# A change to a kernel

A Trainium2 kernel in raw Bass. Each change is traced through the code before it is run; then its result is given, and at the end why.

## The inputs

From the reference program:

~~~python
D_MODEL = 1024
BATCH = 1
SEQ = 512
DEPTH = 1
NSA_HEADS = 8
NSA_KV_GROUPS = 2
NSA_HPG = NSA_HEADS // NSA_KV_GROUPS
NSA_HEAD_DIM = 64
CMP_BLOCK = 32
CMP_STRIDE = 16
CMP_HIDDEN = 256
SLC_BLOCK = 64
SLC_COUNT = 16
WINDOW = 512
Q_BLOCK = 128
ROPE_THETA = 500000.0
ROPE_DIM = NSA_HEAD_DIM // 4
RET_HEADS = 4
RET_HEAD_DIM = 128
RET_CHUNK = 128
RET_ROT_BASE = 10000.0
MLP_HIDDEN = 4 * D_MODEL
NORM_EPS = 1e-6
NEG = -1e30
BIG = 1e30
NSA_Q_W = NSA_HEADS * NSA_HEAD_DIM
NSA_KV_W = NSA_KV_GROUPS * NSA_HEAD_DIM
RET_W = RET_HEADS * RET_HEAD_DIM
IN_SIZES = (NSA_Q_W, NSA_KV_W, NSA_KV_W, NSA_KV_W, NSA_KV_W, NSA_KV_W, NSA_KV_W, 3 * NSA_HEADS,
            RET_W, RET_W, RET_W, RET_W, D_MODEL, D_MODEL)
IN_WIDTH = sum(IN_SIZES)
DEPTH_2 = 2
N_A_LAYERS = DEPTH_2 // 2
N_B_LAYERS = DEPTH_2 - N_A_LAYERS
MLSTM_HEADS = 8
MLSTM_QK_DIM = D_MODEL // 2 // MLSTM_HEADS
MLSTM_V_DIM = D_MODEL // MLSTM_HEADS
MLSTM_CHUNK = 64
MLSTM_IN = sum(MLSTM_SPLITS)
D_FF = 2816
def setup_inputs(seed=0):
    out = dict(first_inputs(seed))
    for name, value in second_inputs(seed + 1).items():
        if name != "x":
            out[name + "_2"] = value
    return out
def setup_inputs(seed=0):
    import zlib
    import numpy as np
    out = dict(_drawn_inputs(seed))
    spreads = {}
    factors = {'cmp_pos_k': 8.0}
    for name, (base, spread) in spreads.items():
        noise = np.random.default_rng([zlib.crc32(name.encode()), seed]).standard_normal(out[name].shape)
        drawn = base * np.exp(spread * noise) if base else spread * noise
        out[name] = __import__('jax').numpy.asarray(drawn.astype(out[name].dtype))
    for name, factor in factors.items():
        out[name] = (out[name] * factor).astype(out[name].dtype)
    return out
~~~

## The kernel

This version passes the check below. Parts that the changes do not touch are left out, as marked.

~~~python
from contextlib import ExitStack
import numpy as np
import concourse.bass as bass
from concourse import mybir
F32, F32R = mybir.dt.float32, mybir.dt.float32r
BF16, I32 = mybir.dt.bfloat16, mybir.dt.int32
ACT = mybir.ActivationFunctionType
ALU = mybir.AluOpType
AX_X = mybir.AxisListType.X
P = 128
S = 512
D = 1024
KT = D // P
TT = S // P
# ... lines 15 to 17 left out
NEG = -1e30
# ... lines 19 to 26 left out
MH, MK, MV = 8, 64, 128
FH, FD = 16, 64
# ... lines 29 to 40 left out
        self.sem = sem
        self.n = 0
def shape_constants():
# ... lines 44 to 67 left out
    at, off = {}, 0
    for k, v in c.items():
        at[k] = (off, off + v.shape[1])
# ... lines 71 to 88 left out
    f.update(mqk=(4, [(KT, 256)]), mg=(1, [(KT, 128)]), mv=(4, [(4, 512)]), mo=(4, [(4, 512)]), mout=(4, [(4, 512)]))
# ... lines 90 to 97 left out
def packed_weights(inputs):
# ... lines 99 to 108 left out
    def rows(name, a, start, groups):
# ... lines 110 to 148 left out
def build(nc, io, at):
    top = ExitStack()
    with top:
        def sb(ctx, name, shape, dt=F32):
            return ctx.enter_context(nc.sbuf_tensor(name, shape, dt))
        def tally(name):
            return Tally(top.enter_context(nc.semaphore(name)))
# ... lines 156 to 159 left out
        with ExitStack() as same:
            a_plain = sb(same, "a_plain", [P, KT, S])
        a_hi = sb(top, "a_hi", [P, KT, S], F32R)
        a_lo = sb(top, "a_lo", [P, KT, S], F32R)
# ... lines 164 to 166 left out
        ident_b = sb(top, "ident_b", [P, P], BF16)
        bias_b = sb(top, "bias_b", [P, P], BF16)
        work4 = sb(top, "work4", [P, 4, S])
        sq, y_part = ([work4[:, 2 * n + r, :] for r in range(2)] for n in range(2))
        with ExitStack() as same:
            gain_row = sb(same, "gain_row", [P, D])
        total = sb(top, "total", [P, S])
# ... lines 174 to 178 left out
        post_col = sb(top, "post_col", [P, TT])
        part_col = sb(top, "part_col", [P, TT])
        conv = sb(top, "conv", [P, 4, 88])
        sizes = (KT * S, KT * S, KT * S, TT * MH * (MV + 1))
        with ExitStack() as same:
            big = [sb(same, f"big{i}", [P, n]) for i, n in enumerate(sizes)]
# ... lines 185 to 191 stand in the diff
            fx_first = sb(same, "fx_first", [P, 4, S], F32R)
        with ExitStack() as same:
            sb(same, "shared_front", [P, 4096])
            pos_i = sb(same, "pos_i", [P, S], I32)
        shared = sb(top, "shared", [P, SHARED])
        neg_max, row_sum = ([sb(top, f"{n}{r}", [P, 4]) for r in range(3)] for n in ("neg_max", "row_sum"))
# ... lines 198 to 200 left out
        def big_tiles(i, first=0, tiles=KT, dt=F32):
            src = big[i] if dt == F32 else big_halves[i]
            return src[:, first * S:(first + tiles) * S].rearrange("p (k s) -> p k s", s=S)
        bank = [top.enter_context(nc.psum_tensor(f"bank{i}", [P, 512], F32)) for i in range(8)]
        def cst(name):
            return const[:, at[name][0]:at[name][1]]
        ident = cst("ident")
# ... lines 208 to 211 left out
        products_done, evacuated = tally("products_done"), tally("evacuated")
        rows_done, rows_out = tally("rows_done"), tally("rows_out")
        part_ready, part_used = tally("part_ready"), tally("part_used")
        gelu_ready, tapped = tally("gelu_ready"), tally("tapped")
        hid_ready, first_out = tally("hid_ready"), tally("first_out")
# ... lines 217 to 219 left out
        sums_ready, root_ready, inv_ready, spread_ready = (tally(n) for n in ("sums_ready", "root_ready", "inv_ready", "spread_ready"))
        halves_done, half_out = tally("halves_done"), tally("half_out")
        gains_in, weights_in = tally("gains_in"), tally("weights_in")
        positions_in, high_staged, den_ready = (tally(n) for n in ("positions_in", "high_staged", "den_ready"))
        scaled, updated, split_hi_done, split_lo_done = (tally(n) for n in ("scaled", "updated", "split_hi_done", "split_lo_done"))
        turned, turned_out, turned_hi = tally("turned"), tally("turned_out"), tally("turned_hi")
        keys_staged = tally("keys_staged")
        staged, scores_ready, max_ready, probs_ready = (tally(n) for n in ("staged", "scores_ready", "max_ready", "probs_ready"))
        probs_turned, probs_copied, out_ready, out_done = (tally(n) for n in ("probs_turned", "probs_copied", "out_ready", "out_done"))
        bias_row_in = [tally(f"bias_row_in{r}") for r in range(2)]
        bias_row_used = tally("bias_row_used")
        logits_ready = tally("logits_ready")
# ... lines 232 to 237 stand in the diff
        gain_row_in, y_taken, y_squared, y_gained, post_rooted = (tally(n) for n in ("gain_row_in", "y_taken", "y_squared", "y_gained", "post_rooted"))
        x_updated, pre_rooted, x_normed, rows_turned, plain_kept = (tally(n) for n in ("x_updated", "pre_rooted", "x_normed", "rows_turned", "plain_kept"))
        x_turned, x_copied = tally("x_turned"), tally("x_copied")
        stored = tally("stored")
        LEAD = 32
        led = [products_done, evacuated, rows_done, rows_out, part_ready, part_used, hi_ready, lo_ready, scores_ready,
               max_ready, probs_ready, probs_turned, probs_copied, out_ready, out_done, staged, keys_staged, bias_row_used,
               logits_ready, gap_ready, decay_ready, head_gated, weighted, gelu_ready, tapped, hid_ready,
# ... lines 246 to 248 left out
        third_w = [a_lo[:, 4 * n:4 * n + 4, :].rearrange("p k s -> p (k s)") for n in range(2)]
# ... lines 250 to 282 left out
        def hi_part(act, spec, nxt, b, q, m, half=None):
# ... lines 284 to 303 left out
            act.activation(dst[0][:, cols], raw[slot][:, cols], ACT.Copy).then_inc(hi_half_ready.sem if half == 0 else hi_ready.sem, 1)
        def lo_part(dve, spec, nxt, b, q, m, half=None):
# ... lines 306 to 316 left out
            if (nxt if beyond else spec).stacked:
                w, src = (x[:, 0:n].rearrange("p (k c) -> p k c", c=P)[:, :, P // 2:P] for x in (dst[0], raw[slot]))
                dve.tensor_tensor(w, src, w.bitcast(F32), ALU.subtract).then_inc(lo_ready.sem, 1)
# ... lines 320 to 329 left out
        def finish(spec):
# ... lines 331 to 336 left out
        def none(eng, b, slot, m):
# ... lines 338 to 402 left out
        def dense(name, chunks, early_dve=none, late_dve=none, early_act=none, late_act=none, tile_ready=None,
# ... lines 404 to 541 left out
        def dense_rows(name, evac_dve=None, evac_act=None, late_dve=none, late_act=none, between=None, xs=None, tile_ready=None):
# ... lines 543 to 546 left out
            def rows(fn):
# ... lines 548 to 553 left out
                            eng.wait_ge(rows_done.sem, m["rows"] + g * (TT - 1) + t + 1)
# ... lines 555 to 592 left out
        a_tiles = [(a_hi[:, k, :], a_lo[:, k, :]) for k in range(KT)]
        def two_chunks(xs):
            return [[[(k * 256 + c * P, x) for k, x in enumerate(xs)] for c in range(2)]]
# ... lines 596 to 660 left out
        def add_and_split(vec, also=None):
# ... lines 662 to 700 left out
            def count():
# ... lines 702 to 719 left out
        def rows_post(name, y, post, xs, ready, low_bank, add, pre, ahead_act=next_weights, ahead_dve=next_weights,
# ... lines 721 to 839 left out
            def high_pair(act, pair):
                for i, k in enumerate(order):
# ... lines 842 to 845 left out
                    act.activation(a_hi[:, k, 2 * P * pair:2 * P * (pair + 1)], turn_banks[k // 2][:, cols], ACT.Copy,
                                   scale=pre(k)).then_inc(split_hi_done.sem, 1)
# ... lines 848 to 1001 left out
        def first_tiles():
# ... lines 1003 to 1007 left out
            b_pool = pool_step.n
            def sync(sp):
                sp.dma_start(gains[:, :], io["gains"]).then_inc(gains_in.sem, 16)
                n = SLOT // 2
                def tile(k):
                    sp.dma_start(xT[:, k, :], io["x_tiles"][:, k, :]).then_inc(x_in[k].sem, 16)
# ... lines 1014 to 1021 left out
                sp.dma_start(const[:, :], io["const"]).then_inc(inputs_in[1].sem, 16)
                sp.dma_start(conv[:, :, :], io["conv"]).then_inc(inputs_in[3].sem, 16)
            def gpsimd(pool):
                pool.memset(ident_b[:, :], 0.0).then_inc(warm_ready.sem, 1)
                for t in led:
                    pool.sem_inc(t.sem, LEAD)
                pool.memset(mean_of[:, :], 1.0 / D).then_inc(pool_step.sem, 1)
                pool.memset(warm[:, :], 1.0).then_inc(pool_step.sem, 1)
                pool.memset(one[:, :], 1.0).then_inc(pool_step.sem, 1)
            def ahead_act(act, second_block):
                act.dma_start(xT[:, 0, :], io["x_tiles"][:, 0, :]).then_inc(x_in[0].sem, 16)
                act.wait_ge(pool_step.sem, b_pool + 3)
# ... lines 1034 to 1038 left out
                def square(k):
# ... lines 1040 to 1042 left out
                    act.activation(sq[k % 2][:, :], xT[:, k, :], ACT.Square).then_inc(squared.sem, 1)
                def high_half(b, half):
                    act.wait_ge(((first_half_in, raw_loaded[0]), (second_half_in, raw_loaded[1]))[b][half].sem, 16)
                    cols = columns_of(SLOT, half)
                    act.activation(w_hi[b][:, cols], raw[b][:, cols], ACT.Copy).then_inc((hi_half_ready, hi_ready)[half].sem, 1)
# ... lines 1048 to 1065 left out
            def ahead_dve(dve, second_block):
# ... lines 1067 to 1071 left out
                def low_half(b, half):
                    dve.wait_ge((hi_half_ready, hi_ready)[half].sem, (0, LEAD)[half] + b + 1)
                    cols = columns_of(SLOT, half)
                    dve.tensor_tensor(w_lo[b][:, cols], raw[b][:, cols], w_hi[b][:, cols].bitcast(F32),
                                      ALU.subtract).then_inc((lo_half_ready, lo_ready)[half].sem, 1)
# ... lines 1077 to 1088 left out
                low_half(1, 0)
                low_half(1, 1)
                for k in range(3, KT):
                    total_of(k)
                second_block(None, 2)
                dve.wait_ge(inputs_in[1].sem, 16)
# ... lines 1095 to 1100 stand in the diff
                pe.wait_ge(warm_ready.sem, 1)
                for n in range(WARM):
                    pe.matmul(bank[7][:, 0:P], ident_b[:, :], ident_b[:, :], start=True, stop=True)
            def end_of_first(pe):
                pe.wait_ge(pool_step.sem, b_pool + 3)
                total_mean(b_sum, KT)(pe)
# ... lines 1107 to 1119 left out
        def scaled_to(dst, scale=1.0):
            def early(dve, b, slot, m):
# ... lines 1122 to 1128 left out
                ins.then_inc(evacuated.sem, 1)
            return early
        def copy_to(dst):
            def early(dve, b, slot, m):
# ... lines 1133 to 1135 left out
                ins.then_inc(evacuated.sem, 1)
            return early
        def add_to(dst):
            def early(dve, b, slot, m):
# ... lines 1140 to 1143 left out
                ins.then_inc(evacuated.sem, 1)
            return early
        def scaled_by(dst, scale):
            def early(dve, b, slot, m):
                dve.wait_ge(products_done.sem, m["prod"] + b + 1)
                for c in range(2):
                    ins = dve.tensor_scalar(dst[:, bass.ds(b * 2 + c, 1), :], bank[2 * slot + c][:, None, :], scale, None, ALU.mult)
                ins.then_inc(evacuated.sem, 1)
            return early
        def positions_load(pos_i):
            def sync(sp):
                sp.dma_start(pos_i[:, :], io["positions"][0:1, :].broadcast_to([P, S])).then_inc(positions_in.sem, 16)
            return {"sync": sync}
        def rope_tables(work, pos_i, freq, cos, sin):
            ang, turns, rest = work
            a0 = at["angles"][0]
            b_a, b_d = tables_act.n, tables_dve.n
            def dve_part(dve):
                dve.wait_ge(positions_in.sem, 16)
                if b_a:
                    dve.wait_ge(tables_act.sem, b_a)
# ... lines 1165 to 1177 left out
                dve.wait_ge(tables_dve.sem, b_d + 1)
# ... lines 1179 to 1181 left out
            def act_part(act):
                act.wait_ge(tables_dve.sem, b_d + 1)
                act.activation(sin[:, :], rest[:, :], ACT.Sin).then_inc(tables_act.sem, 1)
                act.wait_ge(tables_dve.sem, b_d + 2)
                act.activation(cos[:, :], turns[:, :], ACT.Sin).then_inc(tables_act.sem, 1)
                act.wait_ge(tables_act.sem, b_a + 1)
                act.activation(sin[:, :], sin[:, :], ACT.Copy, scale=const[:, a0 + freq + 1:a0 + freq + 2]).then_inc(tables_act.sem, 1)
            tables_act.n += 3
            tables_dve.n += 2
            return dve_part, act_part
        def rotate(dve, x, swapped_x, cos, sin):
            like = list(x.shape)
            dve.tensor_tensor(x, x, cos[:, None, :].broadcast_to(like), ALU.mult)
# ... lines 1195 to 1201 stand in the diff
            probs_t = [lent[0:2], lent[2:4]]
            def turned_keys(p, e, j):
                return probs_t[p][e][:, j, j * P:S] if j < 3 else probs_t[p][e][:, 1, 0:P]
            score_bank, turn_bank, out_bank = bank[0:4], bank[4:6], (bank[7], bank[6])
            b_st, b_s, b_m, b_p, b_hi = staged.n, scores_ready.n, max_ready.n, probs_ready.n, high_staged.n
            b_n, b_t, b_c, b_o, b_d = weighted.n, probs_turned.n, probs_copied.n, out_ready.n, out_done.n
            b_e, b_ro, b_cd = free
            heads = [slice(64 * e, 64 * e + 64) for e in range(2)]
            held = [space(n) for n in range(pairs)]
            once = 2 if static else 0
            each = 1 if static else 2
# ... lines 1213 to 1217 left out
            def members(u):
                return [(i, (i + 1) * P, at) for i, at in GROUPS[u % G]]
            def parts_until(u):
                return 2 * (TT * (u // G) + sum(len(x) for x in GROUPS[:u % G]))
            def prob(u, e):
                return probs[2 * (u % 3) + e]
            def column(x, u, r, e):
                return x[u % 3][:, 2 * r + e:2 * r + e + 1]
# ... lines 1226 to 1228 left out
            def last_of(u):
                return u is not None and u % G == G - 1
            def tensor(pe):
                def score(u):
                    n = u // G
                    q, k = held[n]
                    out = [score_bank[2 * (u % 2) + e] for e in range(2)]
                    if u < 2:
                        pe.wait_ge(evacuated.sem, b_e - 1 + u)
# ... lines 1238 to 1255 stand in the diff
                        pe.wait_ge(rows_out.sem, b_ro)
                        pe.wait_ge(cmp_dve.sem, b_cd)
                    pe.wait_ge(weighted.sem, b_n + parts_until(u + 1))
                    for e in range(2):
                        if u >= 1:
                            pe.wait_ge(probs_copied.sem, b_c + 2 * u + e - 1)
                        for i, w, at in members(u):
                            for j in range(at, at + w, P):
                                last = pe.transpose(turn_bank[e][:, j:j + P], prob(u, e)[:, j:j + P], ident)
                        last.then_inc(probs_turned.sem, 1)
                def values(u):
                    n, p = u // G, u // G % 2
                    pe.wait_ge(probs_copied.sem, b_c + 2 * u + 2)
                    if n >= 2:
                        pe.wait_ge(out_done.sem, b_d + (n // 2 if together else n - 1))
                    out = out_bank[0 if together else p]
                    vals = v_of(n)
                    for j in range(TT):
                        for e in range(2):
                            rows = slice(64 * e, 64 * e + 64)
# ... lines 1276 to 1287 left out
            def stage_low(dve, n):
                for r, (st, src) in enumerate(stagings(n)):
                    dve.wait_ge(high_staged.sem, b_hi + once + n * each + r + 1)
                    dve.tensor_tensor(st[1], src, st[0].bitcast(F32), ALU.subtract).then_inc(staged.sem, 1)
            def begin_dve(dve):
                if static:
                    for p in range(2):
                        k = held[p][1]
                        dve.wait_ge(high_staged.sem, b_hi + p + 1)
                        dve.tensor_tensor(k[1], k_of(p), k[0].bitcast(F32), ALU.subtract).then_inc(staged.sem, 1)
# ... lines 1298 to 1310 stand in the diff
                    dve.wait_ge(probs_ready.sem, b_p + parts_until(u + 1))
                    dve.reciprocal(row_sum[u % 3][:, 0:count], row_sum[u % 3][:, 0:count])
                    dve.drain()
                    for r, (i, w, at) in enumerate(members(u)):
                        for e in range(2):
                            x, scale = prob(u, e)[:, at:at + w], column(row_sum, u, r, e)
                            if factor is None:
                                ins = dve.tensor_scalar(x, x, scale, None, ALU.mult)
                            else:
                                ins = dve.tensor_scalar(x, x, scale, factor(n, e, i), ALU.mult, ALU.mult)
                            ins.then_inc(weighted.sem, 1)
                def take(u):
# ... lines 1323 to 1328 left out
                    finish(dve, n, out_bank[0 if together else p]).then_inc(out_done.sem, 1)
# ... lines 1330 to 1339 left out
            def stage_high(act, n):
                if n == 1:
                    act.wait_ge(evacuated.sem, b_e)
                elif n >= 2:
                    act.wait_ge(scores_ready.sem, b_s + G * (n - 1))
                for st, src in stagings(n):
                    act.activation(st[0], src, ACT.Copy).then_inc(high_staged.sem, 1)
            def begin_act(act):
                if static:
                    for p in range(2):
                        act.activation(held[p][1][0], k_of(p), ACT.Copy).then_inc(high_staged.sem, 1)
                stage_high(act, 0)
# ... lines 1352 to 1363 stand in the diff
                    if n >= 2:
                        act.wait_ge(out_ready.sem, b_o + n - 1)
                    for e in range(2):
                        act.wait_ge(probs_turned.sem, b_t + 2 * u + e + 1)
                        for i, w, at in members(u):
                            if i == 3:
                                act.activation(turned_keys(p, e, 3), turn_bank[e][:, 3 * P:4 * P], ACT.Copy)
                            m = min(i + 1, 3)
                            last = act.activation(probs_t[p][e][:, 0:m, i * P:(i + 1) * P],
                                                  turn_bank[e][:, at:at + m * P].rearrange("p (j t) -> p j t", t=P), ACT.Copy)
# ... lines 1374 to 1398 left out
        def first_projections(o, vg, gate, tables, first_attention):
# ... lines 1400 to 1411 left out
            b_pool = pool_step.n
            def clear(pool):
                pool.memset(work4[:, 2:4, :], 0.0).then_inc(pool_step.sem, 1)
                pool.memset(o[:, 0:3, :], 0.0).then_inc(pool_step.sem, 1)
                pool.memset(v_blk[:, :, :, :], 0.0).then_inc(pool_step.sem, 1)
# ... lines 1417 to 1422 left out
            def swaps(pool):
                pool.wait_ge(pool_step.sem, b_pool + 3)
                pool.wait_ge(evacuated.sem, e_q + 2)
                partners(pool, 1, q_swapped[:, :, :], qk[:, 0:4, :])
                pool.wait_ge(tables_act.sem, 3)
                pool.memset(blk[:, :, :, :, NC:CB], 0.0).then_inc(pool_step.sem, 1)
                pool.wait_ge(evacuated.sem, e_q + 4)
                partners(pool, 2, k_swapped[:, 1:3, :], qk[:, 6:8, :])
            def first_swap(act, b, slot, m):
                if b == 0:
                    act.wait_ge(pool_step.sem, b_pool + 3)
                    act.wait_ge(evacuated.sem, e_q + 3)
# ... lines 1435 to 1452 left out
            def halves_swapped(pe):
                pe.wait_ge(evacuated.sem, e_q + 3)
                pe.wait_ge(rotated.sem, b_rot + 1)
                pe.matmul(bank[0][:, :], cst("swap_ret"), qk[:, 4, :], start=True, stop=True)
                pe.matmul(bank[1][:, :], cst("swap_ret"), qk[:, 5, :], start=True, stop=True).then_inc(cmp_pe.sem, 1)
            def hidden(pe):
                pe.wait_ge(evacuated.sem, e_q + 4)
                pe.wait_ge(pool_step.sem, b_pool + 4)
                lag = 6
                for n in range(CB // 2 + lag):
                    for s, j in ((0, n), (1, n - lag)):
                        if j == 0:
                            pe.wait_ge(inputs_in[1 + s].sem, b_in[1 + s] + 16)
                            pe.wait_ge(cmp_dve.sem, d0 + s + 1)
# ... lines 1467 to 1532 left out
            def softmax(dve):
# ... lines 1534 to 1543 left out
                for g in range(KV):
# ... lines 1545 to 1553 left out
                    dve.tensor_tensor(sc[:, g, :, :, :], sc[:, g, :, :, :], coef[:, g, :, :, None].broadcast_to([P, TT, 4, CB]),
                                      ALU.mult).then_inc(cmp_dve.sem, 1)
            def probs_copied_dve(dve):
                for g in range(KV):
                    dve.wait_ge(cmp_pe.sem, p0 + 9 + g)
                    dve.tensor_copy(probs_t[:, g, :], bank[5 + g][:, :]).then_inc(cmp_dve.sem, 1)
            def outputs_copied(dve):
# ... lines 1561 to 1563 left out
                last.then_inc(cmp_dve.sem, 1)
# ... lines 1565 to 1567 left out
            def hidden_copies(act):
                act.wait_ge(cmp_pe.sem, p0 + 4)
                turned_hid = bank[5][:, 0:2 * P].rearrange("p (t s g c) -> p t s g c", t=2, s=2, c=CB)
                act.activation(hid_k[:, :, :, :], turned_hid[:, :, 0, :, :], ACT.Copy).then_inc(cmp_act.sem, 1)
# ... lines 1572 to 1574 left out
            def exponentials(act):
                for g in range(KV):
                    act.wait_ge(cmp_dve.sem, d0 + 5 + g)
                    act.activation(sc[:, g, :, :, :], sc[:, g, :, :, :], ACT.Exp).then_inc(cmp_act.sem, 1)
            def small_loads(sp):
                for s, n in enumerate(("cmp_pos_k", "cmp_pos_v")):
                    sp.dma_start(pe_rows[:, s, :], io[n][0].rearrange("(j l) d -> j (l d)", l=2)).then_inc(inputs_in[0].sem, 16)
                for s, n in enumerate(("cmp_k_w2", "cmp_v_w2")):
                    sp.dma_start(w2[:, s, :, :], io[n][0].rearrange("(t p) d -> p t d", p=P)).then_inc(second_in.sem, 16)
            def large_loads(sp):
                for s, n in enumerate(("cmp_k_w1", "cmp_v_w1")):
                    sp.dma_start(w1[s][:, :, :], io[n][0].rearrange("(j p) n -> p j n", p=P)).then_inc(inputs_in[1 + s].sem, 16)
# ... lines 1587 to 1618 left out
            attention_stage, begin_exp, begin_dve = first_attention((evacuated.n + 4, b_rows, cmp_dve.n))
            def ahead_act(act, second_block):
                second_block()
                hidden_copies(act)
                act.wait_ge(rows_out.sem, b_rows)
# ... lines 1624 to 1647 left out
        def nsa(o, vg, gate, free):
            qk = big_tiles(0)
            space = [big_tiles(1, 4 * r, 4, F32R) for r in range(2)]
            def factor(n, e, i):
                col = 3 * (n // 2) + 12 * e + n % 2 + 1
                return gate[:, i, col:col + 1]
            def finish(dve, n, out):
                dst = o[:, n // 2, :]
                return dve.tensor_tensor(dst, out[:, :], dst, ALU.add)
# ... lines 1657 to 1663 stand in the diff
            cat_hi, cat_lo = big_tiles(0, dt=F32R), big_tiles(1, dt=F32R)
            swapped_q, swapped_k = big_tiles(0, 4, 4), big_tiles(1, 4, 4)
            h = [qk[:, n, :].rearrange("p (t d) -> p t d", d=RD) for n in range(RH)]
            wts, decay = [region(2048 * e, TT, S) for e in range(2)], [region(4096 + S * e, S) for e in range(2)]
            b_att, b_done = out_ready.n, out_done.n
            b_rot = rotated.n
            b_hi, b_lo = split_hi_done.n, split_lo_done.n
            b_w0, b_table = weighted.n, tables_act.n
            def transfers(pool):
# ... lines 1673 to 1676 left out
                for n in range(RH):
                    if n >= 2:
                        pool.wait_ge(weighted.sem, b_w0 + TT * (n - 1))
                    pool.dma_start(decay[n % 2], io["decay"][:, n, :]).then_inc(decays_in[n % 2].sem, 16)
            def split_act(act):
                act.wait_ge(out_done.sem, b_done)
                for k in range(4):
                    act.activation(cat_hi[:, k, :], o[:, k, :], ACT.Copy).then_inc(split_hi_done.sem, 1)
            def split_dve(dve):
                for k in range(4):
                    dve.wait_ge(split_hi_done.sem, b_hi + k + 1)
                    dve.tensor_tensor(cat_lo[:, k, :], o[:, k, :], cat_hi[:, k, :].bitcast(F32), ALU.subtract).then_inc(split_lo_done.sem, 1)
# ... lines 1689 to 1703 left out
            b_hg, b_r, b_t, b_th, b_to, b_rows, b_a = head_gated.n, root_ready.n, turned.n, turned_hi.n, turned_out.n, rows_out.n, act_step.n
# ... lines 1705 to 1709 left out
            def scores(pe, n, tiles):
                if n == 0:
                    pe.wait_ge(rotated.sem, b_rot + 2)
                    pe.wait_ge(rows_out.sem, b_rows)
# ... lines 1714 to 1745 left out
            def gate(dve, n):
                dve.wait_ge(out_done.sem, b_od + n + 1)
                dve.wait_ge(act_step.sem, b_a + 1)
# ... lines 1749 to 1752 left out
            def low_turned(dve, n):
                dve.wait_ge(turned_hi.sem, b_th + n + 1)
                dve.tensor_tensor(cat_lo[:, 4 + n, :], turn_bank[n][:, :], cat_hi[:, 4 + n, :].bitcast(F32), ALU.subtract).then_inc(turned_out.sem, 1)
# ... lines 1756 to 1761 left out
            def roots(act, r):
                x = slice(2 * r, 2 * r + 2)
                act.wait_ge(out_done.sem, b_od + 2 * r + 2)
                act.activation(root[:, x, :], ssq[:, x, :], ACT.Sqrt, scale=1.0 / RD, bias=EPS).then_inc(root_ready.sem, 1)
# ... lines 1766 to 1857 left out
        def mixing(rows, sigs, b_gate, begin):
# ... lines 1859 to 1906 left out
            add_dve, split_dve, split_act, count, b_sum, ready = add_and_split(lambda k: gain(1, k))
# ... lines 1908 to 1910 left out
        def mlp(rows, spare, h_hi, h_lo, b_sum, ready):
# ... lines 1912 to 1938 left out
                for g in range(4):
                    b_hid, b_part = hid_ready.n, part_ready.n
# ... lines 1941 to 1951 left out
                    else:
                        add_dve, split_dve, split_act, count, b_sum, ready = add_and_split(
# ... lines 1954 to 1956 left out
                first = {"vector": lambda dve: dve.tensor_tensor(final_pre[:, :], gains[:, 2 * KT:3 * KT], gains[:, 3 * KT:4 * KT], ALU.mult)}
# ... lines 1958 to 2013 left out
        def mlstm(ctx, b_sum, ready, rows, spare):
# ... lines 2015 to 2024 left out
            lf, ig, t1, t2, fsum, mrun, one = (rows[n // 2][0:MH, n % 2, :] for n in range(7))
# ... lines 2026 to 2048 left out
            b_a, b_d, b_p, b_st = act_step.n, dve_step.n, pe_step.n, rows_stored.n
# ... lines 2050 to 2107 left out
            b_t, b_th, b_to = turned.n, turned_hi.n, turned_out.n
            b_row = [t.n for t in bias_row_in]
# ... lines 2110 to 2123 left out
                pool.dma_start(io["row_scratch"][0:MH, :], t2[:, :]).then_inc(rows_stored.sem, 16)
# ... lines 2125 to 2128 left out
                    pool.dma_start(m_row[n % 2], io["row_scratch"][n:n + 1, :].broadcast_to([P, S])).then_inc(bias_row_in[n % 2].sem, 16)
# ... lines 2130 to 2334 left out
            def gates_out(act, u):
                g, t = u // TT, u % TT
                if t < TT - 1:
                    act.wait_ge(rows_done.sem, m["rows"] + g * (TT - 1) + t + 1)
                else:
                    act.wait_ge(products_done.sem, m["prod"] + 2 * g + 2)
                act.activation(og_all[:, 4 * g:4 * g + 4, t, :], bank[t % 2][:, :].rearrange("p (h d) -> p h d", d=MV), ACT.Tanh,
                               scale=half_col[:, t:t + 1]).then_inc(rows_out.sem, 1)
# ... lines 2343 to 2414 left out
        def ffn(l, begin, y, u, z, free):
                h_hi, h_lo = big_tiles(1, dt=F32R), big_tiles(2, dt=F32R)
                h_tiles = [(h_hi[:, k, :], h_lo[:, k, :]) for k in range(KT)]
                b_pool = pool_step.n
                def margins(pool):
                    free(pool)
                    for r in range(2):
                        pool.memset(u[r][:, :, 0:2], 0.0).then_inc(pool_step.sem, 1)
                pool_step.n += 2
                stages = [{"gpsimd": margins, "vector": lambda dve: dve.wait_ge(pool_step.sem, b_pool + 2)}]
                for g, (f0, n) in enumerate(FG):
# ... lines 2426 to 2429 left out
                    def first_tap(act, b, slot, m, tap=tap):
                        act.wait_ge(first_out.sem, m["first"] + b + 1)
                        act.wait_ge(hid_ready.sem, m["hid"] + 2 * b - 2)
# ... lines 2433 to 2437 left out
                    def late_act(act, b, slot, m, tap=tap, first_tap=first_tap):
                        if not second(slot, m):
                            first_tap(act, b, slot, m)
                        act.wait_ge(evacuated.sem, m["evac"] + b + 1)
# ... lines 2442 to 2445 left out
                        act.wait_ge(hid_ready.sem, m["hid"] + 2 * b + 1)
                        act.activation(h_hi[:, bass.ds(b, 1), :], z[slot][:, 0:1, :], ACT.Copy).then_inc(part_ready.sem, 1)
                    def early_dve(dve, b, slot, m):
# ... lines 2449 to 2456 left out
                        dve.tensor_copy(u[slot][:, 1, 2:S + 2], bank[home(b, slot, m) + 1][:, :]).then_inc(evacuated.sem, 1)
                    def late_dve(dve, b, slot, m, tap=tap):
                        dve.wait_ge(first_out.sem, m["first"] + b + 1)
                        for c in range(2):
                            if c == 1:
                                dve.wait_ge(evacuated.sem, m["evac"] + b + 1)
# ... lines 2463 to 2469 left out
                        dve.tensor_tensor(z[slot][:, 0, :], z[slot][:, 0, :], z[slot][:, 1, :], ALU.mult).then_inc(hid_ready.sem, 1)
                        dve.wait_ge(hid_ready.sem, m["hid"] + 2 * b + 1)
                        dve.wait_ge(part_ready.sem, m["part"] + b + 1)
                        dve.tensor_tensor(h_lo[:, bass.ds(b, 1), :], z[slot][:, 0:1, :], h_hi[:, bass.ds(b, 1), :].bitcast(F32),
                                          ALU.subtract).then_inc(hid_ready.sem, 1)
                    b_hid, b_part = hid_ready.n, part_ready.n
# ... lines 2476 to 2483 left out
                    up_ready = (lambda b_hid, b_part: lambda k: ((part_ready.sem, b_part + k + 1), (hid_ready.sem, b_hid + 2 * k + 2)))(b_hid, b_part)
# ... lines 2485 to 2491 left out
        def fox(y, begin, small):
                gT = y
                with ExitStack() as inner:
                    kT, qT = big_tiles(1), big_tiles(2)
                    v = big[3][:, 0:TT * FH * FD].rearrange("p (t n) -> p t n", t=TT)
                    with ExitStack() as tmp:
                        bias = sb(tmp, "fx_bias", [FH, 1])
                        lf, t1, t2, one = (x[0:FH, :] for x in small)
                        b_in = inputs_in[0].n
                        inputs_in[0].n += 16
                        def bias_load(sp):
                            sp.dma_start(bias[:, :], io["kv_b_f_2"].rearrange("(h a) -> h a", a=1)).then_inc(inputs_in[0].sem, 16)
                        def v_rows(dve, grp, t):
                            return dve.tensor_copy(v[:, t, bass.ds(grp * 512, 512)], bank[4 + t][:, :])
                        def f_rows(dve, b, slot, m):
                            dve.wait_ge(products_done.sem, m["prod"] + b + 1)
                            dve.tensor_copy(lf[:, :], bank[2 * slot][64:64 + FH, :])
                            dve.drain()
# ... lines 2510 to 2522 stand in the diff
                            dve.drain()
                            dve.tensor_scalar(lf[:, :], lf[:, :], bias[:, 0:1], None, ALU.add)
                            dve.drain()
                            sig_begin(dve)
                        def gate_sums(dve, b, slot, m):
                            if b == 0:
# ... lines 2529 to 2560 stand in the diff
                                ins = act.activation(gT[:, b * 2 + c, :], bank[2 * slot + c][:, :], ACT.Sigmoid)
                            ins.then_inc(evacuated.sem, 1)
                        stage, ready = split_gained(lambda k: gain(4, k), y)
                        stages.append(stage)
                        stages.append(dense("fg", two_chunks(a_tiles), none, none, none, gates_act, tile_ready=ready))
                def space(n):
                    if n == 0:
                        return [[fx_first[:, r + h, :] for h in range(2)] for r in (0, 2)]
# ... lines 2569 to 2578 stand in the diff
                        act.wait_ge(out_done.sem, b_done + k + 1)
                        act.activation(a_hi[:, k, :], gT[:, k, :], ACT.Copy).then_inc(split_hi_done.sem, 1)
                def split_low(dve, tiles):
                    for k in tiles:
                        dve.wait_ge(split_hi_done.sem, b_hi + k + 1)
# ... lines 2584 to 2595 stand in the diff
                b_out = out_ready.n
                return stages + more, begin, lambda pool: pool.wait_ge(out_ready.sem, b_out)
        y = big_tiles(0)
        o, vg, gate = region(0, 4, S), region(5120, TT, 280), region(6240, TT, GATES)
        tables = [region(6336 + S * n, S) for n in range(2)]
        sigs = [work4[:, 0:2, :], work4[:, 2:4, :], region(5120, 2, S), region(5120 + 2 * S, 2, S)]
        stages = first_projections(o, vg, gate, tables, lambda free: nsa(o, vg, gate, free))
# ... lines 2603 to 2605 left out
        rows = [x[:, 0:2 * S].rearrange("p (c s) -> p c s", s=S) for x in flat]
        u, z = [x[:, :].rearrange("p (c s) -> p c s", s=S + 2) for x in flat[0:2]], rows[2:4]
        spare = region(8 * (S + 2), 2, S), region(8 * (S + 2) + 2 * S, 4, S)
        with ExitStack() as ctx:
# ... lines 2610 to 2613 left out
            more, begin, free = mlstm(ctx, *sums, rows, spare)
# ... lines 2615 to 2617 left out
            more, begin, free = fox(y, begin, [x[:, n, :] for x in spare for n in range(2)])
# ... lines 2619 to 2625 left out
def kernel(**inputs):
# ... lines 2627 to 2629 left out
    packed, at, decay = shape_constants()
    arrays, io = {}, {}
    def give(name, a):
        arrays[f"in_{name}"] = a
        io[name] = nc.dram_tensor(f"in_{name}", a.shape, mybir.dt.from_np(a.dtype), kind="ExternalInput").ap()
# ... lines 2635 to 2646 left out
    io["row_scratch"] = nc.dram_tensor("row_scratch", (FH, S), F32, kind="Internal").ap()
    give("post_gains", np.ascontiguousarray(np.concatenate([np.asarray(inputs["norm_mix_post_2"]), np.asarray(inputs["norm_ffn_post_2"])], 0)))
    io["out"] = nc.dram_tensor("out_x", (S, D), F32, kind="ExternalOutput").ap()
# ... lines 2650 to 2652 left out
~~~

## The check

Each version is built for the chip and then run in the instruction-level simulator with its race detector on. The run must end, and the outputs must be finite and agree with the reference within bounds. A version can fail by a data race, a semaphore race, a deadlock, NaN or inf, wrong values, a read of memory that it has not written, or a refusal by the build. The simulator fills memory that was never written with NaN and refuses most reads of bytes that still belong to an earlier tile.

## Change 1, to the kernel above

~~~diff
--- before.py
+++ after.py
@@ -185,7 +185,8 @@
         big_halves = [sb(top, f"big_halves{i}", [P, n], F32R) for i, n in enumerate(sizes)]
         SHARED = 7424
         with ExitStack() as same:
-            parts, sel = sb(same, "fx_parts", [P, S], BF16), sb(same, "fx_sel", [P, FH * P], BF16)
+            fx_bias_first = sb(same, "fx_bias_first", [P, 2, S])
+            sb(same, "fx_unused", [P, 256])
             fx_probs_t = [sb(same, f"fx_probs_t{n}", [P, 3, S]) for n in range(4)]
         with ExitStack() as same:
             sb(same, "shared_probs", [P, 4352])
@@ -232,6 +233,7 @@
         gap_ready, decay_ready, head_gated, weighted = (tally(n) for n in ("gap_ready", "decay_ready", "head_gated", "weighted"))
         act_step, dve_step, pe_step, pool_step = (tally(n) for n in ("act_step", "dve_step", "pe_step", "pool_step"))
         rows_stored = tally("rows_stored")
+        key_bias_in = [tally(f"key_bias_in{n}") for n in range(3)]
         cmp_pe, cmp_dve, cmp_act, tables_dve, tables_act = (tally(n) for n in ("cmp_pe", "cmp_dve", "cmp_act", "tables_dve", "tables_act"))
         swapped, decays_in = [tally(f"swapped{n}") for n in range(5)], [tally(f"decays_in{r}") for r in range(2)]
         rotated, second_in = tally("rotated"), tally("second_in")
@@ -1095,6 +1097,8 @@
                 dve_root(dve)
             def constants(dve):
                 dve.tensor_copy(ident_b[:, :], ident)
+                dve.memset(total[:, 0:S - P], 0.0)
+                dve.tensor_copy(total[:, S - P:S], cst("causal_bias"))
                 dve.tensor_copy(bias_b[:, :], cst("causal_bias"))
                 dve.wait_ge(inputs_in[3].sem, 16)
             def warm_up(pe):
@@ -1195,7 +1199,7 @@
             dve.tensor_tensor(swapped_x, swapped_x, sin[:, None, :].broadcast_to(like), ALU.mult)
             dve.drain()
             return dve.tensor_tensor(x, x, swapped_x, ALU.add)
-        def attention(turns_n, q_of, k_of, v_of, static, space, factor, finish, together, lent, probs, free, key_bias=None, ends=None):
+        def attention(turns_n, q_of, k_of, v_of, static, space, factor, finish, together, lent, probs, free, bias_of, bias_ready=None, causal=False, ends=None):
             GROUPS = (((0, 0), (1, P)), ((2, 0),), ((3, 0),))
             G, LAG, pairs = len(GROUPS), 3, 2 * turns_n
             groups = G * pairs
@@ -1238,18 +1242,18 @@
                     if u % G == 0:
                         pe.wait_ge(staged.sem, b_st + staged_for(n))
                     if u >= 2:
-                        pe.wait_ge(probs_ready.sem, b_p + parts_until(u - 1))
+                        pe.wait_ge(max_ready.sem, b_m + 2 * (u - 1))
                     for a, b in ((0, 0), (0, 1), (1, 0)):
                         for i, w, at in members(u):
                             for e in range(2):
-                                pe.matmul(out[e][:, at:at + w], q[a][heads[e], i * P:(i + 1) * P], k[b][heads[e], 0:w],
-                                          start=a == 0 and b == 0 and at == 0, stop=False)
-                    if key_bias is not None:
+                                last = pe.matmul(out[e][:, at:at + w], q[a][heads[e], i * P:(i + 1) * P], k[b][heads[e], 0:w],
+                                                 start=a == 0 and b == 0 and at == 0,
+                                                 stop=not causal and a == 1 and (i, at) == GROUPS[u % G][-1])
+                    if causal:
                         for i, w, at in members(u):
-                            key_bias(pe, [x[:, at:at + w] for x in out], n, w)
-                    for i, w, at in members(u):
-                        for e in range(2):
-                            last = pe.matmul(out[e][:, at + i * P:at + w], ident_b[:, :], bias_b[:, :], start=False, stop=(i, at) == GROUPS[u % G][-1])
+                            for e in range(2):
+                                last = pe.matmul(out[e][:, at + i * P:at + w], ident_b[:, :], bias_b[:, :], start=False,
+                                                 stop=(i, at) == GROUPS[u % G][-1])
                     last.then_inc(scores_ready.sem, 1)
                 def turn(u):
                     if u == 0:
@@ -1298,13 +1302,15 @@
                 stage_low(dve, 0)
             def vector(dve):
                 def maximum(u):
+                    if bias_ready is not None and u % G == 0:
+                        dve.wait_ge(*bias_ready(u // G))
                     dve.wait_ge(scores_ready.sem, b_s + u + 1)
                     if u >= 3:
-                        dve.wait_ge(probs_ready.sem, b_p + parts_until(u - 2))
+                        dve.wait_ge(probs_turned.sem, b_t + 2 * u - 4)
                     for e in range(2):
                         for r, (i, w, at) in enumerate(members(u)):
-                            last = dve.tensor_reduce(column(neg_max, u, r, e), score_bank[2 * (u % 2) + e][:, at:at + w], AX_X, ALU.max,
-                                                     negate=True)
+                            last = dve.tensor_tensor_reduce(prob(u, e)[:, at:at + w], score_bank[2 * (u % 2) + e][:, at:at + w], bias_of(u // G, e, i),
+                                                            -1.0, -3 * NEG, ALU.add, ALU.min, column(neg_max, u, r, e))
                         last.then_inc(max_ready.sem, 1)
                 def weigh(u):
                     n, count = u // G, 2 * len(members(u))
@@ -1352,12 +1358,10 @@
                 act.activation(warm[:, :], one[:, :], ACT.Exp)
             def scalar(act):
                 def exponential(u):
-                    if u >= 3:
-                        act.wait_ge(probs_turned.sem, b_t + 2 * u - 4)
                     for e in range(2):
                         act.wait_ge(max_ready.sem, b_m + 2 * u + e + 1)
                         for r, (i, w, at) in enumerate(members(u)):
-                            act.activation(prob(u, e)[:, at:at + w], score_bank[2 * (u % 2) + e][:, at:at + w], ACT.Exp,
+                            act.activation(prob(u, e)[:, at:at + w], prob(u, e)[:, at:at + w], ACT.Exp, scale=-1.0,
                                            bias=column(neg_max, u, r, e), accum_out=column(row_sum, u, r, e)).then_inc(probs_ready.sem, 1)
                 def copy(u):
                     n, p = u // G, u // G % 2
@@ -1657,7 +1661,7 @@
             return attention(HQ // 2, lambda n: qk[:, n // 2, :], lambda n: qk[:, 6 + n % 2, :], lambda n: vg[:, :, n % 2 * P:n % 2 * P + P], True,
                              lambda n: [[x[:, r + n % 2, :] for x in space] for r in (0, 2)], factor, finish, True,
                              [big_tiles(3, 3 * e, 3) for e in range(2)] + [region(2048 + 1536 * e, 3, S) for e in range(2)],
-                             sq + y_part + [big_tiles(3)[:, r, :] for r in (6, 7)], free)
+                             sq + y_part + [big_tiles(3)[:, r, :] for r in (6, 7)], free, lambda n, e, i: total[:, (TT - 1 - i) * P:S])
         def retention(o, tables, sigs):
             qk = big_tiles(2)
             vg = big[3][:, 0:TT * 2 * RH * RD].rearrange("p (t g n) -> p t g n", t=TT, g=2)
@@ -2510,13 +2514,8 @@
                             dve.tensor_tensor(lf[:, :], bank[2 * slot][0:FH, :], lf[:, :], ALU.add).then_inc(evacuated.sem, 1)
                         stages = [{"sync": bias_load}]
                         stages.append(dense("fk", two_chunks(a_tiles), copy_to(kT), **begin))
-                        b_a, b_d, b_pool = act_step.n, dve_step.n, pool_step.n
+                        b_a, b_d = act_step.n, dve_step.n
                         sig_begin, sig_log, sig_end = log_sigmoid(lf[:, :], t1[:, :], t2[:, :], b_a, b_d)
-                        b_hid = hid_ready.n
-                        def clear(pool):
-                            pool.wait_ge(hid_ready.sem, b_hid)
-                            pool.memset(parts[:, :], 0.0).then_inc(pool_step.sem, 1)
-                            pool.memset(sel[:, :], 0.0).then_inc(pool_step.sem, 1)
                         def gate_bias(dve, b, slot, m):
                             dve.memset(one[:, :], 1.0)
                             dve.wait_ge(inputs_in[0].sem, b_in + 16)
@@ -2529,32 +2528,31 @@
                                 sig_end(dve)
                                 dve.tensor_tensor_scan(t2[:, :], one[:, :], lf[:, :], 0.0, ALU.mult, ALU.add)
                                 dve.drain()
-                                dve.tensor_scalar(t1[:, :], t2[:, :], -1.0, None, ALU.mult)
-                                dve.wait_ge(pool_step.sem, b_pool + 1)
-                                dve.drain()
-                            else:
-                                rows = slice(32 * (b - 1), 32 * (b - 1) + FH)
-                                dve.tensor_copy(parts[rows, :], t1[:, :])
-                                dve.drain()
-                                if b < 3:
-                                    dve.tensor_copy(t2[:, :], parts[rows, :])
-                                    dve.drain()
-                                    dve.tensor_tensor(t1[:, :], t1[:, :], t2[:, :], ALU.subtract)
-                                    dve.drain()
+                                dve.tensor_scalar(t1[:, :], t2[:, :], -1.0, None, ALU.mult).then_inc(dve_step.sem, 1)
                         def gate_logs(act, b, slot, m):
                             if b == 0:
                                 sig_log(act)
-                                act.wait_ge(pool_step.sem, b_pool + 2)
-                            else:
-                                rows = slice(32 * (b - 1), 32 * (b - 1) + FH)
-                                act.activation(sel[rows, :].rearrange("p (h q) -> p h q", q=P),
-                                               ident[0:FH, 0:FH, None].broadcast_to([FH, FH, P]), ACT.Copy)
-                        stages.append({"gpsimd": clear})
+                        b_row, b_in_bias = rows_stored.n, [t.n for t in key_bias_in]
+                        def bias_tile(n):
+                            return fx_bias_first[:, :, :] if n == 0 else a_lo[:, 4 + 2 * (n % 2):6 + 2 * (n % 2), :].bitcast(F32)
+                        def bias_loaded(n):
+                            return (0, 1) if n == 0 else (1 + n % 2, (n + 1) // 2)
+                        def bias_rows(pool, n):
+                            for e in range(2):
+                                head = 2 * n + e
+                                pool.dma_start(bias_tile(n)[:, e, :], io["row_scratch"][head:head + 1, :].broadcast_to([P, S])).then_inc(
+                                    key_bias_in[bias_loaded(n)[0]].sem, 16)
+                        def first_bias_rows(pool):
+                            pool.wait_ge(dve_step.sem, b_d + 2)
+                            pool.dma_start(io["row_scratch"][:, :], t1[:, :]).then_inc(rows_stored.sem, 16)
+                            pool.wait_ge(rows_stored.sem, b_row + 16)
+                            bias_rows(pool, 0)
+                        rows_stored.n += 16
                         act_step.n += 1
-                        dve_step.n += 1
-                        pool_step.n += 2
+                        dve_step.n += 2
                         stages.append(dense("ff", [[[(k * P, a_tiles[k]) for k in range(KT)]]], f_rows, gate_bias))
                         stages.append(dense_rows("fv", evac_dve=v_rows, late_dve=gate_sums, late_act=gate_logs))
+                        stages.append({"gpsimd": first_bias_rows})
                         def gates_act(act, b, slot, m):
                             act.wait_ge(products_done.sem, m["prod"] + b + 1)
                             for c in range(2):
@@ -2569,10 +2567,19 @@
                     return [[x[:, r + n % 2, :] for x in (a_hi, a_lo)] for r in (0, 2)]
                 def finish(dve, n, out):
                     return dve.tensor_tensor(gT[:, n, :], out[:, :], gT[:, n, :], ALU.mult)
-                def key_bias(pe, out, n, w):
-                    for e in range(2):
-                        head = (2 * n + e) * P
-                        pe.matmul(out[e], sel[:, head:head + P], parts[:, 0:w], start=False, stop=False)
+                def bias_ready(n):
+                    which, count = bias_loaded(n)
+                    return key_bias_in[which].sem, b_in_bias[which] + 32 * count
+                b_max, b_evac = max_ready.n, evacuated.n
+                def next_bias_rows(pool):
+                    for n in range(1, FH // 2):
+                        if n < 3:
+                            pool.wait_ge(evacuated.sem, b_evac + 4)
+                        else:
+                            pool.wait_ge(max_ready.sem, b_max + 2 * 3 * (n - 1))
+                        bias_rows(pool, n)
+                for n in range(FH // 2):
+                    key_bias_in[bias_loaded(n)[0]].n += 32
                 b_hi, b_lo, b_done = split_hi_done.n, split_lo_done.n, out_done.n
                 def split_high(act):
                     for k in range(KT):
@@ -2584,12 +2591,12 @@
                         dve.tensor_tensor(a_lo[:, k, :], gT[:, k, :], a_hi[:, k, :].bitcast(F32), ALU.subtract).then_inc(split_lo_done.sem, 1)
                 attend, begin_act, begin_dve = attention(
                     FH // 4, lambda n: qT[:, n, :], lambda n: kT[:, n, :], lambda n: v[:, :, n * P:(n + 1) * P], False, space, None, finish, False,
-                    fx_probs_t, sq + y_part + [a_plain[:, r, :] for r in (4, 5)], (evacuated.n + 4, rows_out.n, cmp_dve.n), key_bias,
-                    lambda dve: split_low(dve, range(KT - 1)))
+                    fx_probs_t, sq + y_part + [a_plain[:, r, :] for r in (4, 5)], (evacuated.n + 4, rows_out.n, cmp_dve.n),
+                    lambda n, e, i: bias_tile(n)[:, e, 0:(i + 1) * P], bias_ready, True, lambda dve: split_low(dve, range(KT - 1)))
                 def begins(begin):
                     return lambda eng, b, slot, m: begin(eng) if b == 2 else None
                 stages.append(dense("fq", two_chunks(a_tiles), scaled_by(qT, float(FD) ** -0.5), begins(begin_dve), none, begins(begin_act)))
-                stages += [attend, {"scalar": split_high, "vector": lambda dve: split_low(dve, [KT - 1])}]
+                stages += [attend, {"gpsimd": next_bias_rows}, {"scalar": split_high, "vector": lambda dve: split_low(dve, [KT - 1])}]
                 split_hi_done.n += KT
                 split_lo_done.n += KT
                 more, begin = rows_post("fout", y, 1, a_tiles, halves_ready(b_hi, b_lo), 0, False, lambda k: gain(8, k))
~~~

### Trace

1. Hunks in order.
 - Shared area: `parts` and `sel` become `fx_bias_first` [P,2,S] plus `fx_unused` [P,256].
 - Three new semaphores `key_bias_in`.
 - `constants` fills `total` with zeros and the causal block.
 - `attention` gains `bias_of`, `bias_ready`, `causal`.
 - `score` waits on `max_ready`; the causal matmul becomes optional.
 - `maximum` becomes a `tensor_tensor_reduce` into `prob`.
 - `exponential` works in place, with no `probs_turned` wait.
 - nsa passes slices of `total`.
 - fox: the selector matmul goes; `t1` travels by DMA through `row_scratch` into bias tiles in `fx_bias_first` and `a_lo[4:8]`, issued by gpsimd.

2. Space. Old: 512·2 + 2048·2 = 5120 B. New: 1024·4 + 256·4 = 5120 B. The four `fx_probs_t` take 24576 B, so the total is 29696 B = 7424·4, exactly `SHARED`. No growth.

3. Arithmetic of the new reduce, reading its operands as scale, seed, combine, reduce. `prob` = −(score+bias); the minimum with seed −3·NEG = 3e30 gives −max. ACT then computes exp(−1·prob + neg_max) = exp(s+b−max). A masked entry is about 1e30, below the seed. There is one PSUM input and one SBUF input, both starting at partition 0; the Trainium skill allows VectorE one tensor input from PSUM. Values agree.

4. nsa slices. For i=0, `total[:, 384:512]` is the causal block; for i=3, 0:512 is 384 zeros plus the block. Widths 128 to 512 match `w`. Does `total` still hold sums of squares that PE needs? The DVE's `dve_root(dve)` stands immediately before `constants`; its wait is left out, as are the other uses of `total` before nsa. No fault can be drawn from the printed lines.

5. Score banks. `score(2)` waits `b_m + 2`, both increments of `maximum(0)`, which is now the last reader of those banks. A middle trip, u=12, waits 22, covering groups 0 to 10. The last, u=23, waits 44, covering groups 0 to 21, and bank pair 1 was last read by group 21. With `causal` false, the last matmul is a=1, e=1 of the last member, and it carries the increment. Order holds.

6. `prob` reuse. `maximum(3)` waits `b_t + 2`, so turn(0) has finished reading slot 0. ACT's lost wait: does `row_sum` slot 0 still have its reader finished? weigh(0) precedes turn(0) through `weighted`, and `max_ready` of group 3 follows turn(0) through DVE, so the chain reaches ACT. Whether DVE issues `weigh(u-3)` before `maximum(u)` rests on the driver loop, which is left out; no deadlock is shown.

7. Bias tiles in fox. n=0 is semaphore 0 at 32. n=1 is semaphore 2 at 32, in rows 6,7. n=2 is semaphore 1 at 32, in rows 4,5. n=3 is semaphore 2 at 64; n=7 is semaphore 2 at 128. Reload n=3 waits `b_max + 12`, six groups, so pairs 0 and 1 have been read; n=7 waits 36, pairs 0 to 5, and its tile was last pair 5's. Two DMAs share a semaphore, but the wait takes the full 32, and the next pair of increments comes only after the DVE has passed that wait. No semaphore race.

8. First loads into `a_lo[4:8]`: `evacuated` at `b_evac + 4` covers all four fq blocks, so PE has finished with `a_tiles`. At the end, `split_low` on DVE overwrites `a_lo` behind its wait for `split_hi_done`, which ACT raises after its waits for every group's `max_ready`, so after the DVE's last reduction, which itself waited for the DMA. Ordered.

9. Gate row staging. The count `b_d + 2` is one increment from the log-sigmoid, as the former `+= 1` shows, plus the new one on `t1`. The store then reads `t1` [16,512], `rows_stored` is awaited, and tile 0 is loaded. `fx_bias_first` covers floats 0 to 1024, the former `u[0]`; the removed `hid_ready` wait is replaced because `dve_step` follows the ffn's DVE work, which itself waited `first_out` and `part_ready`. Closed.

10. Who next writes the bytes of `t1`? fox receives `[x[:, n, :] for x in spare for n in range(2)]`, with `spare = region(8 * (S + 2), 2, S), ...`. 8·514 = 4112, so `lf` is 4112..4624, `t1` is 4624..5136, `t2` is 5136..5648, `one` is 5648..6160 in `shared`. `fx_first` lies behind `shared_probs` of 4352 floats in the aliased block: row 0 is 4352..4864, row 1 is 4864..5376. Thus `t1`, partitions 0..15, overlaps `fx_first` rows 0 and 1.

11. `space(0)` gives query high = row 0, low = row 1. `begin_act` runs in fq at b=2 and calls `stage_high(act, 0)`; for n=0 neither branch waits, and `act.activation(st[0], src, ACT.Copy)` writes row 0 over `t1[:, 0:240]`. `stage_low` then writes row 1 on DVE over the rest, waiting only `high_staged`.

12. Is the store's read of `t1` ordered before those writes? The store signals `rows_stored`, awaited only by gpsimd in `first_bias_rows`. Gpsimd then raises `key_bias_in[0]` by its loads; the sole printed waiter is DVE in `maximum(0)`, which needs `scores_ready` of group 0 and so comes after staging. In the old code `t1`'s last readers were DVE copies, and ACT met DVE again through fg and fq. Now the reader is a DMA, and DVE's `dve_step` increment only starts it. ACT passing fg says nothing of its completion.

13. Could a gpsimd edge appear in between? The next printed gpsimd stage in fox is `next_bias_rows`, after `attend`, itself waiting on fq. The dense bodies are partly left out, but no printed line carries `rows_stored` or a later gpsimd step to ACT before fq block 2. In time the DMA may well finish during fg; that is timing, not order.

14. DRAM side. mLSTM's reads of `row_scratch` land in `bias_row_in` tiles consumed before the fox gate work on DVE, so the new store follows them, as far as the printed lines go.

15. Weighing. The arithmetic, counts and tile rotation hold. The lone concrete fault is the unordered write-after-read between the `row_scratch` store reading `t1` and the staging into `fx_first`. The forecast is a data race reported there, with the reservation that omitted stage glue might order it.

Verdict before the run: it fails with a data race (chance of passing: 32 in 100).

### Result

The version failed with a data race.

~~~text
RaceCondition: Single-core race (core 0)
WRITE(fx_first) without proper synchronization with prior op READ(shared) that updates rows_stored to 32, but this WRITE only waited on rows_stored >= 16. The prior op is SDMA packets on SWDGE queue 0 (qPoolDynamic) engines 0,1,2,3,4,5,6,7,8,9,10,11,12,13,14,15 (#25 on engine 0).
Prior Instruction I-6745 :  PL DMACopy wait:S[dve_step]>=5 out=[dt.float32@row_scratch_set:[[512, 16], [1, 512]]] in=[dt.float32@shared_set+4624:[[7424, 16], [1, 512]]] queue=qPoolDynamic mode=Copy oob_is_err=True cce_op=AluOpType.bypass single_packet=False ant_dge_precooked=False  update:S[rows_stored]+=16
Current Instruction I-2202 : ACT Activation out=[dt.float32r@fx_first_set:[[2048, 128], [1, 512]]] in=[dt.float32@big2_set:[[4096, 128], [1, 512]], 0, 1, 0] func=ActivationFunctionType.Copy  update:S[high_staged]++1
~~~

## Trying a fix

Steps 10 to 13 found it. I-6745 is the `row_scratch` store reading `t1` at shared float 4624, raising `rows_stored` to 32. I-2202 is ACT staging the first query into `fx_first` row 0 while it knows only 16. ACT must wait `b_row + 16` before `begin_act`.

~~~diff
--- before.py
+++ after.py
@@ -2594,7 +2594,10 @@
                     fx_probs_t, sq + y_part + [a_plain[:, r, :] for r in (4, 5)], (evacuated.n + 4, rows_out.n, cmp_dve.n),
                     lambda n, e, i: bias_tile(n)[:, e, 0:(i + 1) * P], bias_ready, True, lambda dve: split_low(dve, range(KT - 1)))
+                def begin_staging(act):
+                    act.wait_ge(rows_stored.sem, b_row + 16)
+                    begin_act(act)
                 def begins(begin):
                     return lambda eng, b, slot, m: begin(eng) if b == 2 else None
-                stages.append(dense("fq", two_chunks(a_tiles), scaled_by(qT, float(FD) ** -0.5), begins(begin_dve), none, begins(begin_act)))
+                stages.append(dense("fq", two_chunks(a_tiles), scaled_by(qT, float(FD) ** -0.5), begins(begin_dve), none, begins(begin_staging)))
                 stages += [attend, {"gpsimd": next_bias_rows}, {"scalar": split_high, "vector": lambda dve: split_low(dve, [KT - 1])}]
                 split_hi_done.n += KT
~~~

The wait puts the completed store before ACT's row 0 write, and `stage_low` on DVE follows through `high_staged`, so row 1 is covered too. Gpsimd needs only `dve_step` from the fv stage before it stores, so no circular wait is printed. The count 32 is the message's own, and no space is added. The remaining risk is a later fault in the bias reloads or bank reuse that this race hid. Chance of passing: 80 in 100.

The patched version passed the check.

The run confirms that ACT's wait ends the reported race and that no second fault stops the check; the patched version was not run on a chip. The patch cures the fault at its place: `begin_staging` holds ACT in the fq stage, so `stage_low` follows through `high_staged`. It gives up the overlap of that first staging with the store and keeps the change whole. `fx_probs_t[2]` also covers the bytes of `t1`, but ACT fills it later, behind the same wait.

## Why change 1 failed

The rule comes from the Trainium skill's DMA page: only the full increment of 16 shows that a DMA is done. The increment that starts the DMA says nothing of its reads. Before the change, DVE copies were the last readers of `t1`, with no DMA among them. The architecture page calls unsynchronised access to the same memory a real hazard, so a chip could store overwritten gate sums.

The trace in hindsight. The forecast was right. Steps 10 to 12 decided it: the aliased floats, and a store whose completion ACT does not await. Step 13 rested on dense bodies left out; the message settles that they give ACT no edge to the store. Steps 4, 6, 9 and 14 leaned partly on left-out lines; the patched version's pass settles them for the checker only.

To carry over. When a copy by a compute engine is replaced by a DMA out of a scratch tile, check who next writes the aliased bytes and whether that write is ordered, directly or through another engine, after the DMA's full completion count. The semaphore that started the DMA does not give that order.
